# A change to a kernel

A Trainium2 kernel in raw Bass. Each change is traced through the code before it is run; then its result is given, and at the end why.

## The inputs

From the reference program:

~~~python
D_MODEL = 1024
BATCH = 1
SEQ = 512
DEPTH = 2
DEC_BATCH = 8
DEC_SEQ = 8
PAST_LEN = 4096
PAGE_SIZE = 128
N_MIXERS = 2
N_HGRN_LAYERS = (DEPTH + 1) // 2
N_S5_LAYERS = DEPTH // 2
HGRN_HEAD_DIM = 128
HGRN_HEADS = D_MODEL // HGRN_HEAD_DIM
HGRN_CHUNK = 32
S5_GROUP_CH = 16
S5_GROUPS = D_MODEL // S5_GROUP_CH
S5_STATE = 64
S5_DT_MIN = 1e-3
S5_DT_MAX = 1e-1
D_FF = 2816
MACARON_SCALE = 0.5
EPS = 1e-6
GATE_FLOOR = 1e-30
kernel_name = "hgrn2_s5_macaron_hybrid_step"
_drawn_inputs = setup_inputs
def setup_inputs(seed: int = 0) -> dict:
    key = jax.random.key(seed)
    ks = iter(jax.random.split(key, 32))
    f32 = jnp.float32
    def nrm(shape, scale):
        return jax.random.normal(next(ks), shape, f32) * scale
    def gain(shape):
        return 1.0 + nrm(shape, 0.02)
    D, F = D_MODEL, D_FF
    G, GC, P = S5_GROUPS, S5_GROUP_CH, S5_STATE
    H, K = HGRN_HEADS, HGRN_HEAD_DIM
    NA, NB = N_HGRN_LAYERS, N_S5_LAYERS
    return {
        "x_prompt": nrm((BATCH, SEQ, D), 1.0),
        "x_sample": nrm((DEC_BATCH, DEC_SEQ, D), 1.0),
        "state_hgrn": nrm((NA, DEC_BATCH, H, K, K), 0.3),
        "state_s5_re": nrm((NB, DEC_BATCH, G, P), 0.1),
        "state_s5_im": nrm((NB, DEC_BATCH, G, P), 0.1),
        "ln_ffn1": gain((DEPTH, D)),
        "ffn1_w_in": nrm((DEPTH, D, 2 * F), D ** -0.5),
        "ffn1_w_out": nrm((DEPTH, F, D), F ** -0.5),
        "ln_mix": gain((DEPTH, D)),
        "ln_ffn2": gain((DEPTH, D)),
        "ffn2_w_in": nrm((DEPTH, D, 2 * F), D ** -0.5),
        "ffn2_w_out": nrm((DEPTH, F, D), F ** -0.5),
        "hgrn_lb_logits": nrm((DEPTH, D), 0.1),
        "hgrn_w_in": nrm((NA, D, 4 * D), D ** -0.5),
        "hgrn_gnorm": gain((NA, K)),
        "hgrn_w_out": nrm((NA, D, D), D ** -0.5),
        "s5_a_re": -0.5 + nrm((NB, G, P), 0.01),
        "s5_a_im": jnp.pi * jnp.arange(P, dtype=f32) + nrm((NB, G, P), 0.01),
        "s5_log_dt": jax.random.uniform(next(ks), (NB, G), f32, math.log(S5_DT_MIN), math.log(S5_DT_MAX)),
        "s5_b_re": nrm((NB, G, P, GC), (2 * GC) ** -0.5),
        "s5_b_im": nrm((NB, G, P, GC), (2 * GC) ** -0.5),
        "s5_c_re": nrm((NB, G, GC, P), (2 * P) ** -0.5),
        "s5_c_im": nrm((NB, G, GC, P), (2 * P) ** -0.5),
        "s5_d": nrm((NB, D), 1.0),
        "s5_w_glu": nrm((NB, D, 2 * D), D ** -0.5),
        "ln_final": gain((D,)),
    }
def setup_inputs(seed=0):
    import zlib
    import numpy as np
    out = dict(_drawn_inputs(seed))
    spreads = {}
    factors = {'ln_ffn1': 3.681,
     'ln_ffn2': 5.747,
     'hgrn_gnorm': 15.982,
     's5_a_re': 16.727,
     's5_c_re': 24.504,
     's5_c_im': 24.648,
     'ln_final': 7.822}
    for name, (base, spread) in spreads.items():
        noise = np.random.default_rng([zlib.crc32(name.encode()), seed]).standard_normal(out[name].shape)
        drawn = base * np.exp(spread * noise) if base else spread * noise
        out[name] = __import__('jax').numpy.asarray(drawn.astype(out[name].dtype))
    for name, factor in factors.items():
        out[name] = (out[name] * factor).astype(out[name].dtype)
    return out
~~~

## The kernel

This version passes the check below. Parts that the changes do not touch are left out, as marked.

~~~python
from contextlib import ExitStack
import concourse.bass as bass
from concourse import mybir
F32 = mybir.dt.float32
F32R = mybir.dt.float32r
I32 = mybir.dt.int32
U8 = mybir.dt.uint8
ALU = mybir.AluOpType
ACT = mybir.ActivationFunctionType
D_MODEL = 1024
SEQ = 512
DEC_BATCH = 8
DEC_SEQ = 8
D_FF = 2816
HEADS = 8
GROUPS = 64
GROUP_CH = 16
# ... lines 18 to 20 left out
P = 128
SAMPLE = DEC_BATCH * DEC_SEQ
T = SEQ + SAMPLE
HALF = T // 2
T_PAD = SEQ + P
BANK = 512
NK = D_MODEL // P
CHUNKS = SEQ // P
# ... lines 29 to 32 left out
LIFT = 8
BLOCKS = T // LIFT
PROMPT_BLOCKS = SEQ // LIFT
ST = GROUPS // 2
ST_CT = ST // NK
G_CT = GROUPS // NK
UNIT = NK * 2 * P
# ... lines 40 to 42 left out
        self.kind, self.name, self.pairs, self.kt, self.cols = kind, name, pairs, kt, cols
        self.size = kt * cols * P
        self.pair0, self.tile0 = at["pair"], at["tile"]
# ... lines 46 to 51 left out
    at = {"pair": 0, "tile": 0}
# ... lines 53 to 67 left out
        self.eng, self.sem, self.base, self.n = eng, sem, 0, 0
# ... lines 69 to 77 left out
        done, self.base, self.n = self.n, self.base + self.n, 0
        return done
def build_trunk(nc, x_prompt, x_sample, state_hgrn, state_s5_re, state_s5_im, ln_ffn1, ffn1_w_in, ffn1_w_out,
# ... lines 81 to 83 left out
    PH, END = phases()
    place = {"at": nc.sbuf_base + (-nc.sbuf_base) % 64}
    limit = nc.sbuf_usable_end
    def sb(name, shape, dt=F32, at=None):
        size = 1 if dt == U8 else 4
        for n in shape[1:]:
            size *= n
        size += -size % 32
        where = place["at"] if at is None else at
        if at is None:
            place["at"] += size
        assert where + size <= limit, (name, where + size, limit)
        return nc.alloc_sbuf_tensor_at(name, shape, dt, offset=where)
    x = sb("x", [P, NK, T])
    h_at = place["at"]
    h_hi = sb("h_hi", [P, NK, T], F32R)
    h_lo = sb("h_lo", [P, NK, T], F32R)
    w_raw = [sb(f"w_raw{j}", [P, UNIT]) for j in range(2)]
    w_hi = [sb(f"w_hi{j}", [P, UNIT], F32R) for j in range(2)]
    w_lo = [sb(f"w_lo{j}", [P, UNIT], F32R) for j in range(2)]
# ... lines 104 to 106 left out
    ident = sb("ident", [P, P])
    ones = sb("ones", [P, P])
    eps_t = sb("eps_t", [P, 1])
    table = sb("table", [P, 1])
    rows_rs = sb("rows_rs", [P, CHUNKS + 1])
# ... lines 112 to 127 left out
    t_a = sb("t_a", [P, T])
# ... lines 129 to 132 left out
    lam_c = sb("lam_c", [P, 3, ST])
    lam_sc = sb("lam_sc", [P, 24, ST])
# ... lines 135 to 138 left out
    b_blk = sb("b_blk", [P, 2, ST_CT, 2 * GROUP_CH])
    c_in = sb("c_in", [P, 2, 2, STATE])
    c_t = sb("c_t", [P, 2, ST_CT, GROUP_CH])
    start_at = place["at"]
    b_pow = sb("b_pow", [P, 2, ST_CT, LIFT * GROUP_CH])
    c_pow = sb("c_pow", [P, 2, ST_CT, (LIFT + 1) * GROUP_CH])
    p_t1 = sb("p_t1", [P, ST_CT * (LIFT + 1) * GROUP_CH])
# ... lines 146 to 152 stand in the diff
    sq_rows = sb("sq_rows", [P, CHUNKS + 1, D_MODEL], at=g_at + 4 * F_GROUPS[0] * T)
    rs_diag = sb("rs_diag", [P, CHUNKS + 1, P], at=t_at + 8 * T)
# ... lines 155 to 214 left out
    y_rows = sb("y_rows", [P, CHUNKS + 1, D_MODEL], at=g_at)
    vec_rows = sb("vec_rows", [P, P], at=start_at)
    lam_in = sb("lam_in", [P, P], at=start_at + 4 * P)
    m_i = [sb(f"m_i{n}", [P, P], I32, at=mask_at + 4 * P * n) for n in range(4)]
    m_f = [sb(f"m_f{n}", [P, P], F32, at=mask_at + 4 * P * (4 + n)) for n in range(4)]
# ... lines 220 to 226 stand in the diff
        return ctx.enter_context(nc.semaphore(name))
    with ctx:
# ... lines 229 to 234 stand in the diff
        diag_done = sem("diag_done")
        vec_in = sem("vec_in")
        lam_ld = sem("lam_ld")
        consts = sem("consts")
        masks_made = sem("masks_made")
        vec_full = sem("vec_full")
        vec_done = sem("vec_done")
        dt_done = sem("dt_done")
        w_dma = [sem(f"w_dma{j}") for j in range(2)]
        w_hi_done = [sem(f"w_hi_done{j}") for j in range(2)]
        w_ready = [sem(f"w_ready{j}") for j in range(2)]
        full = [sem(f"full{s}") for s in range(2)]
        free = [sem(f"free{s}") for s in range(2)]
        x_full = sem("x_full")
        x_read = sem("x_read")
# ... lines 250 to 253 left out
        norm_full = sem("norm_full")
        sd_done = sem("sd_done")
# ... lines 256 to 270 left out
        kz_done = sem("kz_done")
        wb_st_done = sem("wb_st_done")
        wc_st_done = sem("wc_st_done")
        kz_st_done = sem("kz_st_done")
        wi_st_done = sem("wi_st_done")
# ... lines 276 to 336 left out
        up_at, at = {}, 0
# ... lines 338 to 343 left out
        NORMS = [(COL["ln_ffn1"], 0), (COL["ln_mix"], 1), (COL["ln_ffn2"], 2), (COL["ln_ffn1"] + NK, 3),
                 (COL["ln_mix"] + NK, None), (COL["ln_ffn2"] + NK, 4), (COL["ln_final"], None)]
        MAKES = {("down", ("ffn1_0", 1)): 1, ("hgrn_out", ("hgrn", 0)): 2, ("down", ("ffn2_0", 1)): 3,
                 ("down", ("ffn1_1", 1)): 4, ("glu", ("s5", 0)): 5, ("down", ("ffn2_1", 1)): 6}
        PIECES = {("down", ("ffn1_0", 0)): 0, ("up", ("ffn1_0", 1)): NK // 2}
# ... lines 349 to 354 stand in the diff
            return flat[:, bass.ds(i * w, n * w)]
        def halves(ap):
            return ap.rearrange("p (h t) -> p h t", h=2)
        def pair(s):
# ... lines 359 to 367 stand in the diff
            return ap.rearrange("p (t n) -> p n t", t=LIFT)
        def back_bank(ct):
            return {NK - 2: 4, NK - 1: 6}.get(ct, 2)
        def turned_back(ct):
            return ps[:, back_bank(ct):back_bank(ct) + 2, 0:HALF]
# ... lines 373 to 375 left out
        def _(sp):
            def load_rows(dst, src):
                sp.dma_start(dst, src).then_inc(vec_in, 16)
# ... lines 379 to 404 left out
            def load_pair(ph, i):
                for j in range(2):
                    sp.wait_ge(w_ready[j], i + ph.pair0)
                    sp.wait_ge(begun, 1)
                    dst = w_raw[j][:, 0:ph.size].rearrange("p (a k c) -> p a k c", a=ph.cols, c=P)
                    src = w_source(ph, j, i)
                    if ph.cols == 2:
                        for a in range(2):
                            sp.dma_start(dst[:, a], src[a]).then_inc(w_dma[j], 16)
                    else:
                        for r in range(2):
                            k0, k1 = r * ph.kt // 2, (r + 1) * ph.kt // 2
                            sp.dma_start(dst[:, 0, k0:k1], src[0][:, k0:k1]).then_inc(w_dma[j], 16)
            def load_piece(ct):
# ... lines 419 to 421 left out
                for r, (b_d, c_d) in enumerate(((s5_b_re, s5_c_re), (s5_b_im, s5_c_im))):
                    b_v = b_d[0].rearrange("g p c -> (g p) c").rearrange("(a s q) c -> a q s c", s=ST_CT, q=P)
                    sp.dma_start(b_in[:, r], b_v[ct]).then_inc(pin, 16)
                    c_v = c_d[0].rearrange("g c p -> (g c) p").rearrange("(a q) p -> a q p", q=P)
                    for d in range(2):
                        sp.dma_start(c_in[:, r, d], c_v[ct]).then_inc(pin, 16)
# ... lines 428 to 440 stand in the diff
                sp.dma_start(wc[b][:], wc_d[ct]).then_inc(wy_ld[b], 16)
            def s_load(h, b):
# ... lines 443 to 451 left out
            for ph in PH:
# ... lines 453 to 467 left out
                elif makes_s5:
                    for i in range(ph.pairs):
                        load_pair(ph, i)
                        if i < NK // 2:
# ... lines 472 to 478 stand in the diff
                    sp.wait_ge(ssq_done, 4 * NK)
                    for r, s in enumerate((state_s5_re, state_s5_im)):
# ... lines 481 to 511 left out
            for c in range(CHUNKS + 1):
# ... lines 513 to 516 left out
                else:
                    sp.dma_start(y_sample.rearrange("b t d -> (b t) d"), y_rows[0:SAMPLE, c, :]).then_inc(y_st, 16)
# ... lines 519 to 525 stand in the diff
        def _(pool):
            nc.gpsimd.memset(ident[:], 0.0).then_inc(begun, 1)
            nc.gpsimd.memset(ones[:], 1.0).then_inc(consts, 1)
            nc.gpsimd.memset(eps_t[:], EPS).then_inc(consts, 1)
# ... lines 530 to 534 left out
            nc.gpsimd.memset(kz[:], 0.0).then_inc(s_st[0], 1)
            nc.gpsimd.memset(b_blk[:], 0.0).then_inc(s_st[1], 1)
# ... lines 537 to 544 left out
        def _(act):
            x_v, w = x_prompt[0].rearrange("(c p) d -> p c d", p=P), D_MODEL // 2
            act.dma_start(x_rows[:, 0:CHUNKS, 0:w], x_v[:, :, 0:w]).then_inc(x_in, 16)
            act.dma_start(x_rows[0:SAMPLE, CHUNKS, :], x_sample.rearrange("b t d -> (b t) d")).then_inc(x_in, 16)
            act.dma_start(x_rows[:, 0:CHUNKS, w:], x_v[:, :, w:]).then_inc(x_rest_in, 16)
            lam_rows = s5_a_re[0].rearrange("g p -> (g p)").rearrange("(s q) -> s q", q=P)
            act.dma_start(lam_in[0:ST, :], lam_rows).then_inc(lam_ld, 16)
            lam_rows = s5_a_im[0].rearrange("g p -> (g p)").rearrange("(s q) -> s q", q=P)
            act.dma_start(lam_in[ST:2 * ST, :], lam_rows).then_inc(lam_ld, 16)
            act.dma_start(dt_in[2 * ST:3 * ST, :], s5_log_dt[0].rearrange("(s g) -> s g", g=2)).then_inc(lam_ld, 16)
            def split(ph, j, i, prev, i_prev):
                if prev is not None:
                    if i_prev is None:
                        s, n = prev.last_use(j)
                        act.wait_ge(full[s], n)
                    elif prev.kind == "glu":
                        for s in range(2):
                            act.wait_ge(full[s], i_prev * 2 + (prev.tile0 + j + 1))
                    elif prev.cols == 2:
                        act.wait_ge(full[1], i_prev * 2 + (prev.tile0 + j + 1))
                    else:
                        act.wait_ge(full[j], i_prev + (prev.tile0 + 1))
                act.wait_ge(w_dma[j], i * 32 + (ph.pair0 * 32 + 32))
                nc.scalar.activation(w_hi[j][:, 0:ph.size], w_raw[j][:, 0:ph.size], ACT.Copy).then_inc(w_hi_done[j], 1)
# ... lines 569 to 582 left out
            def norm_tile(r, m, taken):
                gain, fill = NORMS[r]
                act.wait_ge(*taken)
                if r:
                    act.wait_ge(ssq_done, m + (r - 1) * NK)
                act.wait_ge(begun, 1)
                if fill is not None:
                    nc.scalar.activation(cols(h_hi, m), cols(x, m), ACT.Copy, scale=vec[:, bass.ds(m + gain, 1)])\
                        .then_inc(h_hi_done, 1)
                if r:
                    nc.scalar.activation(sq[:], cols(x, m), ACT.Square).then_inc(sq_done, 1)
                if r == len(NORMS) - 1:
                    nc.scalar.activation(cols(y_n, m), cols(x, m), ACT.Copy, scale=vec[:, bass.ds(m + gain, 1)])\
                        .then_inc(yn_done, 1)
            def root(r):
                act.wait_ge(norm_full, r + 1)
                nc.scalar.activation(halves(sq[:]), ps[:, 4:6, 0:HALF], ACT.Sqrt, scale=1.0 / D_MODEL, bias=eps_t[:])\
                    .then_inc(sd_done, 1)
            act.wait_ge(vec_full, 1)
            nc.scalar.activation(vec[:, 0:NVEC], ps[:, 0, 0:NVEC], ACT.Copy).then_inc(vec_done, 1)
            act.wait_ge(vec_done, 1)
            def square_rows(c):
                n = P if c < CHUNKS else SAMPLE
# ... lines 606 to 625 stand in the diff
                ins = nc.scalar.activation(rs_diag[0:n, c, 0:n], ident[0:n, 0:n], ACT.Copy, scale=rows_rs[0:n, c:c + 1])
            ins.then_inc(diag_done, 1)
            def take_rstd():
                act.wait_ge(norm_full, 1)
                nc.scalar.activation(rstd[:, 0:SEQ], ps[:, 4, :], ACT.Copy)
                nc.scalar.activation(rstd[:, SEQ:T], ps[:, 5, 0:SAMPLE], ACT.Copy).then_inc(sd_done, 1)
            def c_piece(ct):
# ... lines 633 to 637 left out
                nc.scalar.activation(o[STATE:P], v[STATE:P, :, 1], ACT.Copy).then_inc(ct_done, 1)
            def store_c(ct):
                act.wait_ge(cpart_done, ct + 1)
                act.wait_ge(begun, 1)
                act.dma_start(wc_d[ct].rearrange("p r s q -> p (r s) q"),
                              c_pow[:, :, :, GROUP_CH:].rearrange("p r s q -> p (r s) q")).then_inc(wc_st_done, 16)
            def store_b_and_taps(ct):
                act.wait_ge(bl_full, ct + 1)
                act.wait_ge(wb_st_done, ct * 16)
                for q in range(2):
                    ins = nc.scalar.activation(wb_st[:, q].rearrange("p s q -> p (s q)"), ps[:, 4 + q, :], ACT.Copy)
                ins.then_inc(wbst_done, 1)
                act.wait_ge(wbst_done, ct + 1)
# ... lines 651 to 664 stand in the diff
                def unit(i, j, last=False):
                    u = i * 2 + (base + j)
                    t = i * 2 + (ph.tile0 + j)
                    piece = ct0 is not None and not last
# ... lines 669 to 675 left out
                    act.wait_ge(free[0], t + 1)
                    act.wait_ge(g_full, u)
                    nc.scalar.activation(t_s[:], t_a[:], ACT.Silu).then_inc(silu_done, 1)
                    act.wait_ge(g_full, u + 1)
                    act.wait_ge(begun, 1)
                    nc.scalar.activation(cols(g_hi, i * 2 + j), t_g[:], ACT.Copy).then_inc(g_hi_done, 1)
# ... lines 682 to 691 left out
            def lift_in(i, j):
# ... lines 693 to 695 left out
                nc.scalar.activation(u_in[j][:], lifted(cols(x, m)), ACT.Copy,
                                     scale=vec[:, bass.ds(m + NORMS[4][0], 1)]).then_inc(u_in_done, 1)
# ... lines 698 to 706 left out
            def take_places(i, j):
                act.wait_ge(t2_full, i * 2 + (j + 1))
                o = u_lift[:, bass.ds(i * (2 * G_CT) + j * G_CT, G_CT), :].rearrange("p g n -> p (g n)")
                nc.scalar.activation(halves(o), ps[:, 6:8, 0:HALF], ACT.Copy).then_inc(t2_read, 1)
# ... lines 711 to 720 left out
            def ffn_down(n, ph):
                r = MAKES.get((ph.kind, ph.name))
                ct0 = PIECES.get((ph.kind, ph.name))
# ... lines 724 to 750 left out
            def hgrn(n_ph, ph):
# ... lines 752 to 760 left out
                def take_turned(m, bank_done, dst, done):
# ... lines 762 to 765 left out
                    nc.scalar.activation(dst[:].rearrange("p c q -> p (c q)"), turned_both, ACT.Copy).then_inc(done, 1)
                def own_values(m):
# ... lines 768 to 770 left out
                    for s in range(DEC_BATCH // 2):
                        ins = nc.scalar.activation(v_seq[0:SAMPLE, s, :], v_tok[0:SAMPLE, CHUNKS, :], ACT.Copy,
                                                   scale=own_half[0:SAMPLE, s:s + 1])
                    ins.then_inc(vseq_done, 1)
                def decayed(m, b, turn):
                    act.wait_ge(s_ld[b], turn * 16 + 16)
                    act.wait_ge(s_st[b], turn * 32 + 1)
# ... lines 778 to 782 left out
                def squares(m):
# ... lines 784 to 787 left out
                    nc.scalar.activation(sq[:, SEQ:T], ps[:, 4, 0:SAMPLE], ACT.Square).then_inc(osq_done, 1)
# ... lines 789 to 792 left out
                def o_high(head):
                    if head is not None:
                        act.wait_ge(og_done, head + 1)
                        act.wait_ge(begun, 1)
                        nc.scalar.activation(cols(o_hi, head), ssq[:], ACT.Copy).then_inc(o_hi_done, 1)
                def step(n, b, m, turn, before, last=False):
# ... lines 799 to 810 left out
                    if before is not None:
                        head_root(before)
# ... lines 813 to 819 stand in the diff
                    if n is not None:
                        if last:
                            split(PH[n_ph + 1], 0, 0, ph, None)
# ... lines 823 to 842 left out
            def s5(n, ph):
                act.wait_ge(norm_full, 5)
# ... lines 845 to 869 left out
                def z_high(ct):
                    act.wait_ge(t3_full, ct + 1)
                    nc.scalar.activation(halves(z_hi[:, ct]), turned_back(ct), ACT.Copy).then_inc(z_hi_done, 1)
# ... lines 873 to 910 left out
            nc.scalar.activation(y_rs[0:SAMPLE, CHUNKS:CHUNKS + 1], ps[0:SAMPLE, 4, CHUNKS:CHUNKS + 1], ACT.Sqrt,
                                 scale=1.0 / D_MODEL, bias=eps_t[0:SAMPLE]).then_inc(rms_root, 1)
# ... lines 913 to 919 left out
        def _(dve):
            link = Chain(dve, dve_link)
            V = nc.vector
            def norm_tile(r, m):
                gain, fill = NORMS[r]
                if fill is not None:
                    dve.wait_ge(h_hi_done, m + (fill * NK + 1))
                    V.scalar_tensor_tensor(out=cols(h_lo, m), in0=cols(x, m), scalar=vec[:, bass.ds(m + gain, 1)],
                                           in1=f32(cols(h_hi, m)), op0=ALU.mult, op1=ALU.subtract).then_inc(h_ready, 1)
                if r:
                    dve.wait_ge(ssq_done, m + (r - 1) * NK)
                    dve.wait_ge(sq_done, m + ((r - 1) * NK + 1))
                    V.tensor_tensor(ssq[:], ssq[:], sq[:], ALU.add).then_inc(ssq_done, 1)
            def rest(ph, j, i):
                dve.wait_ge(w_hi_done[j], i + (ph.pair0 + 1))
                n = ph.size
                V.tensor_tensor(w_lo[j][:, 0:n], w_raw[j][:, 0:n], f32(w_hi[j][:, 0:n]), ALU.subtract)\
                    .then_inc(w_ready[j], 1)
# ... lines 938 to 945 left out
            def clear_ssq(r):
                dve.wait_ge(norm_full, r)
                V.memset(ssq[:], 0.0).then_inc(ssq_zero, 1)
                dve.wait_ge(ssq_zero, r)
            def reciprocal(r):
                dve.wait_ge(sd_done, r + 1)
                if r:
                    V.reciprocal(rstd[:], sq[:]).then_inc(rstd_done, 1)
# ... lines 954 to 975 stand in the diff
            def bounds():
                a0, a1 = vec[:, COL["lb"]:COL["lb"] + NK], vec[:, COL["lb"] + NK:COL["lb"] + 2 * NK]
# ... lines 978 to 1003 left out
            def make_masks():
# ... lines 1005 to 1014 stand in the diff
                link(V.tensor_tensor(v, differ, m_f[1][:], ALU.mult))
                link(V.tensor_tensor(masks[:, 0, :], query, key, ALU.is_equal))
                link(V.tensor_copy(masks_s[:, 0, :], masks[0:SAMPLE, 0, 0:SAMPLE]))
                link(V.tensor_scalar(m_f[2][:], v, float(DEC_SEQ), None, ALU.is_lt))
                for n, half in enumerate(HALVINGS):
                    link(V.tensor_scalar(m_f[3][:], v, float(half), None, ALU.is_ge))
                    link(V.tensor_copy(masks[:, n + 1, :], m_f[3][:]))
                    if n + 1 < SAMPLE_LEVELS:
                        link(V.tensor_tensor(masks_s[:, n + 1, :], m_f[3][0:SAMPLE, 0:SAMPLE],
                                             m_f[2][0:SAMPLE, 0:SAMPLE], ALU.mult))
            def row(k):
                return lam_sc[:, k, :]
# ... lines 1027 to 1033 stand in the diff
                link(exp_of(row(0), ST))
            def lambda_bar():
# ... lines 1036 to 1185 left out
            def ffn_up(n, ph):
                base = up_at[ph.name]
                ct0 = PIECES.get((ph.kind, ph.name))
                if (ph.kind, ph.name) in READS:
                    reciprocal(READS[(ph.kind, ph.name)])
                def unit(i, j, last=False):
# ... lines 1192 to 1194 left out
                    if ct0 is not None and not last:
                        if j == 0:
                            b_part(i + ct0)
# ... lines 1198 to 1204 stand in the diff
                    dve.wait_ge(free[1], t + 1)
                    dve.wait_ge(silu_done, u + 1)
# ... lines 1207 to 1210 left out
                first = 0
                if ph is PH[0]:
# ... lines 1213 to 1230 left out
                    first = 5
                if ph.name == ("ffn1_1", 0):
# ... lines 1233 to 1247 left out
                    unit(3, 1)
                    decay_table()
                    first = 4
                link.settle()
                at, per = link.base, PIECE_LINKS if ct0 is not None else 0
                if ct0 is not None:
                    for j in range(2):
                        unit(0, j)
                    assert link.n == per
                    link.n = 0
                    first = 1
                if first < ph.pairs - 1:
                    with dve.Fori(first, ph.pairs - 1) as i:
# ... lines 1261 to 1270 left out
            def down(n, ph):
                r = MAKES.get((ph.kind, ph.name))
                ct0 = PIECES.get((ph.kind, ph.name))
# ... lines 1274 to 1278 left out
                if r == 4:
                    link(V.memset(band[:], 0.0))
                    V.memset(band[:, P - GROUP_CH:P], 1.0).then_inc(band_done, 1)
                scale = 1.0 if ph.kind == "hgrn_out" else 0.5
                def unit(i, j, last=False):
# ... lines 1284 to 1293 left out
                    V.scalar_tensor_tensor(out=halves(cols(x, m)), in0=pair(j), scalar=scale, in1=halves(cols(x, m)),
                                           op0=ALU.mult, op1=ALU.add).then_inc(free[j], 1)
# ... lines 1296 to 1319 left out
            def hgrn(n_ph, ph):
# ... lines 1321 to 1324 left out
                def level(m, b, n):
# ... lines 1326 to 1354 left out
                    if n < SAMPLE_LEVELS:
                        ins = V.copy_predicated(score[0:SAMPLE, SEQ:T], masks_s[:, n, :],
                                                ps[0:SAMPLE, 6 + n % 2, 0:SAMPLE])
# ... lines 1358 to 1364 stand in the diff
                    V.tensor_scalar(f_t[:], f_t[:], GATE_FLOOR, None, ALU.max)
                    V.tensor_scalar(k_t[b][:], k_t[b][:], lb_c[:, bass.ds(n, 1)], None, ALU.mult).then_inc(gates_done, 1)
                def chain(m, b, turn):
# ... lines 1368 to 1370 left out
                    for c in range(1, CHUNKS):
                        decay = e_t[:, 560 + c:561 + c]
                        out = s_chunk[:, c, :] if c < CHUNKS - 1 else s_end[b][:]
                        if c == CHUNKS - 1:
                            dve.wait_ge(s_st[b], turn * 32 + 1)
# ... lines 1376 to 1380 left out
                def tail(m, b):
# ... lines 1382 to 1391 left out
                    V.scalar_tensor_tensor(out=ssq[:, SEQ:T], in0=ps[:, 4, 0:SAMPLE], scalar=gn,
                                           in1=s_g[b][:, SEQ:T], op0=ALU.mult, op1=ALU.mult).then_inc(on_done, 1)
                def invert(head, quarter):
                    if head is not None:
                        dve.wait_ge(osd_done, head + 1)
                        at = slice(quarter * T // 4, (quarter + 1) * T // 4)
                        V.reciprocal(o_rs[:, at], sq[:, at]).then_inc(inv_done, 1)
# ... lines 1399 to 1403 left out
                def o_rest(head):
                    if head is not None:
                        dve.wait_ge(o_hi_done, head + 1)
                        V.tensor_tensor(cols(o_lo, head), ssq[:], f32(cols(o_hi, head)), ALU.subtract).then_inc(o_ready, 1)
# ... lines 1408 to 1488 left out
            def s5(n, ph):
# ... lines 1490 to 1564 left out
                def unit(i, j, last=False):
# ... lines 1566 to 1570 left out
                    dve.wait_ge(free[1], t + 1)
                    V.tensor_tensor(halves(t_a[:]), pair(0), halves(t_s[:]), ALU.mult).then_inc(free[0], 1)
                    dve.wait_ge(free[0], t + 1)
                    x_m = cols(x, m).rearrange("p (n t) -> p n t", t=LIFT)
                    V.tensor_tensor(x_m, x_m, placed(t_a[:]), ALU.add).then_inc(gs_done, 1)
# ... lines 1576 to 1587 left out
            V.reciprocal(y_rs[0:SAMPLE, CHUNKS:CHUNKS + 1], y_rs[0:SAMPLE, CHUNKS:CHUNKS + 1]).then_inc(rms_done, 1)
# ... lines 1589 to 1595 left out
        def _(pe):
            M = nc.tensor
            def turn(out, t, n=P, w=P):
                return M.transpose(out, t, ident[0:n, 0:n])
            def sum_tokens(r):
# ... lines 1601 to 1609 left out
                for h in range(2):
                    ins = M.matmul(ps[:, 4 + h, 0:HALF], ones[:], ssq[:, h * HALF:(h + 1) * HALF], start=True, stop=True)
                ins.then_inc(norm_full, 1)
# ... lines 1613 to 1628 stand in the diff
            def tokens(m):
                b = 4 + 2 * (m % 2)
                if m >= 2:
                    pe.wait_ge(x_read, m - 1)
                for c in range(CHUNKS):
                    turn(ps[:, b, c * P:(c + 1) * P], x_rows[:, c, m * P:(m + 1) * P])
                turn(ps[:, b + 1, 0:SAMPLE], x_rows[0:SAMPLE, CHUNKS, m * P:(m + 1) * P], SAMPLE).then_inc(x_full, 1)
            pe.wait_ge(consts, 3)
            pe.wait_ge(x_in, 32)
# ... lines 1638 to 1663 stand in the diff
                def before(k):
                    pe.wait_ge(h_ready, fill * NK + k + 1)
# ... lines 1666 to 1668 left out
            def ffn_up(ph):
                first = reads_norm(ph) if (ph.kind, ph.name) in READS else None
                ct0 = PIECES.get((ph.kind, ph.name))
                def pair_of(i, j0=0, first=None, piece=ct0 is not None):
                    if piece:
# ... lines 1674 to 1680 stand in the diff
                pair_of(0, int(ph is PH[0]), first)
                if ct0 is None:
# ... lines 1683 to 1694 left out
            def b_turned(ct):
                pe.wait_ge(bpart_done, ct + 1)
                pe.wait_ge(wbst_done, ct)
                for r in range(2):
                    for st in range(ST_CT):
                        ins = turn(ps[:, 4 + r, st * P:(st + 1) * P], b_pow[:, r, st])
                ins.then_inc(bl_full, 1)
# ... lines 1702 to 1714 stand in the diff
            def blocks_first(i, j, early=True):
                pe.wait_ge(u_in_done, i * 2 + (j + 1))
                if j or not isinstance(i, int) or i:
# ... lines 1718 to 1729 left out
            def down(ph):
                ct0 = PIECES.get((ph.kind, ph.name))
# ... lines 1732 to 1769 left out
            def hgrn(ph):
# ... lines 1771 to 1843 left out
                def step(n, b, m, last=False):
                    first = reads_norm(ph) if isinstance(n, int) and n == 0 else None
# ... lines 1846 to 1848 left out
                    done = 0
# ... lines 1850 to 2038 left out
~~~

## The check

Each version is built for the chip and then run in the instruction-level simulator with its race detector on. The run must end, and the outputs must be finite and agree with the reference within bounds. A version can fail by a data race, a semaphore race, a deadlock, NaN or inf, wrong values, a read of memory that it has not written, or a refusal by the build. The simulator fills memory that was never written with NaN and refuses most reads of bytes that still belong to an earlier tile.

## Change 1, to the kernel above

~~~diff
--- before.py
+++ after.py
@@ -146,7 +146,7 @@
     p_t2 = sb("p_t2", [P, ST_CT * (LIFT + 1) * GROUP_CH])
     mask_at = place["at"]
     wb_st = sb("wb_st", [P, 2, ST_CT, P])
-    kz = sb("kz", [2 * GROUP_CH, ST_CT, (2 * LIFT - 1) * GROUP_CH])
+    kz = sb("kz", [P, (2 * LIFT - 1) * GROUP_CH])
     ffn_end = place["at"]
     assert place["at"] <= limit
     x_rows = sb("x_rows", [P, CHUNKS + 1, D_MODEL], at=g_at)
@@ -220,7 +220,7 @@
     ps = nc.alloc_psum_tensor("ps", [P, 8, BANK], F32)
     wb_d = nc.dram_tensor("wb_d", (NK, P, 2, ST_CT, P), F32).ap()
     wc_d = nc.dram_tensor("wc_d", (NK, P, 2, ST_CT, P), F32).ap()
-    kz_d = nc.dram_tensor("kz_d", (NK, 2, GROUP_CH, ST_CT, (2 * LIFT - 1) * GROUP_CH), F32).ap()
+    kz_d = nc.dram_tensor("kz_d", (NK, G_CT, GROUP_CH, (2 * LIFT - 1) * GROUP_CH), F32).ap()
     wi_d = nc.dram_tensor("wi_d", (NK, P, G_CT, P), F32).ap()
     ctx = ExitStack()
     def sem(name):
@@ -229,6 +229,8 @@
         begun = sem("begun")
         x_in = sem("x_in")
         x_rest_in = sem("x_rest_in")
+        first_high = sem("first_high")
+        first_low = sem("first_low")
         rows_sq = sem("rows_sq")
         rows_root = sem("rows_root")
         rows_done = sem("rows_done")
@@ -349,6 +351,8 @@
         READS = {("up", ("ffn1_0", 0)): 0, ("hgrn_in", ("hgrn", 0)): 1, ("up", ("ffn2_0", 0)): 2,
                  ("up", ("ffn1_1", 0)): 3, ("up", ("ffn2_1", 0)): 5}
         Y_BANK = [6, 0, 2, 4, 6]
+        SPARE = 3
+        BROADCAST = 2
         def cols(t, i, n=1):
             flat = t[:].rearrange("p a b -> p (a b)")
             w = t.shape[2]
@@ -359,9 +363,11 @@
             return ps[:, 2 * s:2 * s + 2, 0:HALF]
         def f32(ap):
             return ap.bitcast(F32)
+        def first_read(ph, i):
+            return (ph.kind, ph.name) in READS and isinstance(i, int) and i == 0
         skip_row = lam_sc[:, 16, :]
-        skip_eq = lam_sc[:, 17:19, :].rearrange("p k s -> p (k s)").rearrange("p (s c) -> p s c", c=GROUP_CH)
-        skip_d = lam_sc[:, 0:2, :].rearrange("p k s -> p (k s)").rearrange("p (s c) -> p s c", c=GROUP_CH)
+        skip_eq = lam_sc[:, 17, 0:GROUP_CH]
+        skip_d = lam_sc[:, 0, 0:GROUP_CH]
         def lifted(ap):
             return ap.rearrange("p (n t) -> p t n", t=LIFT)
         def placed(ap):
@@ -428,13 +434,12 @@
             def matrices_stored():
                 sp.wait_ge(wb_st_done, 16 * NK)
                 sp.wait_ge(wc_st_done, 16 * NK)
-                sp.wait_ge(kz_st_done, 32 * NK)
+                sp.wait_ge(kz_st_done, 16 * NK)
             def spread_taps(ct):
                 for t in range(LIFT):
                     at = (LIFT - 1 - t) * GROUP_CH
-                    for g in range(2):
-                        dst = wi_d[ct, t * GROUP_CH:(t + 1) * GROUP_CH].rearrange("c (s g) q -> g c s q", g=2)[g]
-                        sp.dma_start(dst, kz_d[ct, g, :, :, at:at + P]).then_inc(wi_st_done, 16)
+                    src = kz_d[ct, :, :, at:at + P].rearrange("g c q -> c g q")
+                    sp.dma_start(wi_d[ct, t * GROUP_CH:(t + 1) * GROUP_CH], src).then_inc(wi_st_done, 16)
             def load_y_matrices(ct):
                 b = ct % 2
                 sp.dma_start(wi[b][:], wi_d[ct]).then_inc(wy_ld[b], 16)
@@ -472,7 +477,7 @@
                             load_piece(i + PIECES[(ph.kind, ph.name)])
                 elif ph.kind == "glu":
                     load_pair(ph, 0)
-                    sp.wait_ge(wi_st_done, 256 * NK)
+                    sp.wait_ge(wi_st_done, 128 * NK)
                     sp.dma_start(wb[0][:], wb_d[0]).then_inc(wb_ld[0], 16)
                     load_y_matrices(0)
                     sp.dma_start(wb[1][:], wb_d[1]).then_inc(wb_ld[1], 16)
@@ -519,7 +524,7 @@
             sp.wait_ge(y_st, 16 * (CHUNKS + 1))
             sp.wait_ge(f_st, 64)
             matrices_stored()
-            sp.wait_ge(wi_st_done, 256 * NK)
+            sp.wait_ge(wi_st_done, 128 * NK)
             for b in range(2):
                 sp.wait_ge(s_st[b], 32 * HEADS // 2 + 1)
         @block.gpsimd
@@ -606,20 +611,26 @@
                 act.wait_ge(x_rest_in, 16)
                 nc.scalar.activation(sq_rows[0:n, c, :], x_rows[0:n, c, :], ACT.Square,
                                      accum_out=rows_rs[0:n, c:c + 1]).then_inc(rows_sq, 1)
-            for m in range(NK):
-                if m == 2:
-                    split(PH[0], 0, 0, None, None)
-                if m == 5:
-                    split(PH[0], 1, 0, None, None)
+            def first_split():
+                act.wait_ge(w_dma[0], 32)
+                for a, done in enumerate((first_high, w_hi_done[0])):
+                    at = slice(a * UNIT // 2, (a + 1) * UNIT // 2)
+                    nc.scalar.activation(w_hi[0][:, at], w_raw[0][:, at], ACT.Copy).then_inc(done, 1)
+            for m in range(2):
                 norm_tile(0, m, (x_read, m + 1))
-                if 1 <= m <= CHUNKS + 1:
-                    square_rows(m - 1)
-                if m == CHUNKS + 1:
-                    act.wait_ge(rows_sq, CHUNKS + 1)
-                    nc.scalar.activation(rows_rs[:, 0:CHUNKS], rows_rs[:, 0:CHUNKS], ACT.Sqrt, scale=1.0 / D_MODEL,
-                                         bias=eps_t[:])
-                    nc.scalar.activation(rows_rs[0:SAMPLE, CHUNKS:], rows_rs[0:SAMPLE, CHUNKS:], ACT.Sqrt,
-                                         scale=1.0 / D_MODEL, bias=eps_t[0:SAMPLE]).then_inc(rows_root, 1)
+            square_rows(0)
+            first_split()
+            for m in range(2, NK):
+                norm_tile(0, m, (x_read, m + 1))
+                if 4 <= m < 6:
+                    square_rows(m - 3)
+            split(PH[0], 1, 0, None, None)
+            for c in range(3, CHUNKS + 1):
+                square_rows(c)
+            act.wait_ge(rows_sq, CHUNKS + 1)
+            nc.scalar.activation(rows_rs[:, 0:CHUNKS], rows_rs[:, 0:CHUNKS], ACT.Sqrt, scale=1.0 / D_MODEL, bias=eps_t[:])
+            nc.scalar.activation(rows_rs[0:SAMPLE, CHUNKS:], rows_rs[0:SAMPLE, CHUNKS:], ACT.Sqrt, scale=1.0 / D_MODEL,
+                                 bias=eps_t[0:SAMPLE]).then_inc(rows_root, 1)
             act.wait_ge(rows_done, 1)
             for c in range(CHUNKS + 1):
                 n = P if c < CHUNKS else SAMPLE
@@ -651,14 +662,11 @@
                 act.wait_ge(begun, 1)
                 act.dma_start(wb_d[ct], wb_st[:]).then_inc(wb_st_done, 16)
                 act.wait_ge(tap_full, ct + 1)
-                act.wait_ge(kz_st_done, ct * 32)
-                nc.scalar.activation(kz[:, :, P - GROUP_CH:],
-                                     ps[0:2 * GROUP_CH, 6, :].rearrange("p (s q) -> p s q", q=P), ACT.Copy)\
-                    .then_inc(kz_done, 1)
+                act.wait_ge(kz_st_done, ct * 16)
+                nc.scalar.activation(kz[:, P - GROUP_CH:], ps[:, 6, 0:P], ACT.Copy).then_inc(kz_done, 1)
                 act.wait_ge(kz_done, ct + 1)
                 act.wait_ge(begun, 1)
-                for g in range(2):
-                    act.dma_start(kz_d[ct, g], kz[GROUP_CH * g:GROUP_CH * (g + 1)]).then_inc(kz_st_done, 16)
+                act.dma_start(kz_d[ct].rearrange("g c q -> (g c) q"), kz[:]).then_inc(kz_st_done, 16)
             def ffn_up(n, ph):
                 base = up_at[ph.name]
                 ct0 = PIECES.get((ph.kind, ph.name))
@@ -813,7 +821,7 @@
                     if m is not None:
                         act.wait_ge(wb_st_done, 16 * NK)
                         act.wait_ge(wc_st_done, 16 * NK)
-                        act.wait_ge(kz_st_done, 32 * NK)
+                        act.wait_ge(kz_st_done, 16 * NK)
                         take_turned(m, vt_full, v_tok, vtok_done)
                     if last:
                         project_f(n, b)
@@ -954,22 +962,32 @@
                     dve.wait_ge(rstd_done, r)
             def scaled(dst, s):
                 return V.tensor_tensor(halves(dst), pair(s), halves(rstd[:]), ALU.mult)
-            for m in range(NK + 1):
-                if m < NK:
-                    b = 4 + 2 * (m % 2)
-                    dve.wait_ge(x_full, m + 1)
-                    V.tensor_copy(x[:, m, 0:SEQ], ps[:, b, :])
-                    V.tensor_copy(x[:, m, SEQ:T], ps[:, b + 1, 0:SAMPLE]).then_inc(x_read, 1)
-                if m:
-                    norm_tile(0, m - 1)
-                if m == 3:
-                    rest(PH[0], 0, 0)
-                if m == 6:
-                    rest(PH[0], 1, 0)
-                if m == NK - 1:
-                    dve.wait_ge(rows_root, 1)
-                    V.reciprocal(rows_rs[:, 0:CHUNKS], rows_rs[:, 0:CHUNKS])
-                    V.reciprocal(rows_rs[0:SAMPLE, CHUNKS:], rows_rs[0:SAMPLE, CHUNKS:]).then_inc(rows_done, 1)
+            def take_tokens(m):
+                b = 4 + 2 * (m % 2)
+                dve.wait_ge(x_full, m + 1)
+                V.tensor_copy(x[:, m, 0:SEQ], ps[:, b, :])
+                V.tensor_copy(x[:, m, SEQ:T], ps[:, b + 1, 0:SAMPLE]).then_inc(x_read, 1)
+            def first_rest():
+                for a, (high, low) in enumerate(((first_high, first_low), (w_hi_done[0], w_ready[0]))):
+                    at = slice(a * UNIT // 2, (a + 1) * UNIT // 2)
+                    dve.wait_ge(high, 1)
+                    V.tensor_tensor(w_lo[0][:, at], w_raw[0][:, at], f32(w_hi[0][:, at]), ALU.subtract).then_inc(low, 1)
+            take_tokens(0)
+            for m in range(1, 3):
+                take_tokens(m)
+                norm_tile(0, m - 1)
+            take_tokens(3)
+            take_tokens(4)
+            first_rest()
+            for m in range(5, NK):
+                take_tokens(m)
+                norm_tile(0, m - 3)
+            for m in range(NK - 3, NK):
+                norm_tile(0, m)
+            rest(PH[0], 1, 0)
+            dve.wait_ge(rows_root, 1)
+            V.reciprocal(rows_rs[:, 0:CHUNKS], rows_rs[:, 0:CHUNKS])
+            V.reciprocal(rows_rs[0:SAMPLE, CHUNKS:], rows_rs[0:SAMPLE, CHUNKS:]).then_inc(rows_done, 1)
             dve.wait_ge(lam_ld, 48)
             V.tensor_copy(lam_in[2 * ST:3 * ST].rearrange("s (g p) -> s g p", g=2),
                           dt_in[2 * ST:3 * ST].unsqueeze(2).to_broadcast([ST, 2, STATE])).then_inc(dt_done, 1)
@@ -1005,10 +1023,9 @@
                 dve.wait_ge(consts, 8)
                 link(V.tensor_tensor(own_half[:], own_seq[:, 0:DEC_BATCH // 2], own_seq[:, DEC_BATCH // 2:], ALU.add))
                 halved = lam_sc[:, 0:2, :].rearrange("p k s -> p (k s)")
-                of_group = ident[:].rearrange("p (s g c) -> p s g c", g=2, c=GROUP_CH)
                 link(V.tensor_tensor(halved, ident[:, 0:P // 2], ident[:, P // 2:P], ALU.add))
                 link(V.tensor_tensor(skip_row, halved[:, 0:2 * GROUP_CH], halved[:, 2 * GROUP_CH:], ALU.add))
-                link(V.tensor_tensor(skip_eq, of_group[:, :, 0], of_group[:, :, 1], ALU.add))
+                link(V.tensor_tensor(skip_eq, skip_row[:, 0:GROUP_CH], skip_row[:, GROUP_CH:], ALU.add))
                 query, key, differ, v = m_i[0][:], m_i[1][:], m_i[2][:], m_f[0][:]
                 link(V.tensor_tensor(differ, query, key, ALU.bitwise_xor))
                 link(V.tensor_tensor(m_f[1][:], query, key, ALU.is_gt))
@@ -1027,7 +1044,7 @@
             a_re, a_im, dt = (lam_c[:, k, :] for k in range(3))
             def step_sizes():
                 dve.wait_ge(vec_full, 2)
-                link(V.tensor_copy(lam_c[:].rearrange("p k s -> p (k s)"), ps[:, 7, 0:3 * ST]))
+                link(V.tensor_copy(lam_c[:].rearrange("p k s -> p (k s)"), ps[:, 5, P:P + 3 * ST]))
                 link(exp_of(dt, ST))
                 link(V.tensor_tensor(row(0), a_re, dt, ALU.mult))
                 link(V.tensor_tensor(row(1), a_im, dt, ALU.mult))
@@ -1198,7 +1215,7 @@
                         else:
                             c_part(i + ct0)
                     dve.wait_ge(full[0], t + 1)
-                    scaled(t_a[:], 0).then_inc(free[0], 1)
+                    scaled(t_a[:], SPARE if first_read(ph, i) and j else 0).then_inc(free[0], 1)
                     dve.wait_ge(full[1], t + 1)
                     scaled(t_b[:], 1).then_inc(free[1], 1)
                     dve.wait_ge(g_ready, u)
@@ -1358,7 +1375,7 @@
                     ins.then_inc(sc_read, 1)
                 def take(dst, s, n, k):
                     dve.wait_ge(full[s], n * 2 + (ph.tile0 + k + 1))
-                    scaled(dst, s).then_inc(free[s], 1)
+                    scaled(dst, SPARE if first_read(ph, n) and (s, k) == (0, 1) else s).then_inc(free[s], 1)
                 def gates(n, b):
                     dve.wait_ge(sig_done, n * 2 + 2)
                     link(V.tensor_scalar(f_t[:], f_t[:], lb_c[:, bass.ds(n, 1)], lb[:, bass.ds(n, 1)], ALU.mult, ALU.add))
@@ -1613,16 +1630,22 @@
             def product(ph, j, a, i, hi, lo, before=None, part=None):
                 k0, k1 = part or (0, ph.kt)
                 s, t = (a, i * 2 + (ph.tile0 + j)) if ph.cols == 2 else (j, i + ph.tile0)
+                spare = first_read(ph, i) and (j, a) == (1, 0)
+                b = SPARE if spare else s
                 if k0 == 0:
-                    pe.wait_ge(w_ready[j], i + (ph.pair0 + 1))
-                    pe.wait_ge(free[s], t)
+                    if ph is PH[0] and (j, a) == (0, 0) and isinstance(i, int):
+                        pe.wait_ge(first_low, 1)
+                    else:
+                        pe.wait_ge(w_ready[j], i + (ph.pair0 + 1))
+                    if not spare:
+                        pe.wait_ge(free[s], t)
                 for k in range(k0, k1):
                     if before is not None:
                         before(k)
                     at = (a * ph.kt + k) * P
                     for n, (w, v) in enumerate(((w_hi, hi), (w_hi, lo), (w_lo, hi))):
                         for h in range(2):
-                            ins = M.matmul(ps[:, 2 * s + h, 0:HALF], w[j][:, at:at + P], v[:, k, h * HALF:(h + 1) * HALF],
+                            ins = M.matmul(ps[:, 2 * b + h, 0:HALF], w[j][:, at:at + P], v[:, k, h * HALF:(h + 1) * HALF],
                                            start=k == 0 and n == 0, stop=k == ph.kt - 1 and n == 2)
                 if k1 == ph.kt:
                     ins.then_inc(full[s], 1)
@@ -1638,26 +1661,26 @@
             tokens(0)
             pe.wait_ge(vec_in, 7 * 16)
             turn(ps[:, 0, 0:NVEC], vec_rows[0:NVEC, :], NVEC).then_inc(vec_full, 1)
-            for m in range(1, NK - 2):
+            for m in range(1, NK - 1):
                 if m == NK // 2:
                     pe.wait_ge(x_rest_in, 16)
                 tokens(m)
             pe.wait_ge(vec_done, 1)
             for m in range(NK):
-                if m < 2:
-                    tokens(NK - 2 + m)
                 for a in range(2):
                     product(PH[0], 0, a, 0, h_hi, h_lo, lambda k: pe.wait_ge(h_ready, k + 1), (m, m + 1))
-                if m == NK - 2:
-                    pe.wait_ge(diag_done, 1)
-                    pe.wait_ge(x_read, NK - 1)
-                    for c in range(CHUNKS):
-                        M.matmul(ps[:, 4, c * P:(c + 1) * P], ones[:], rs_diag[:, c, :], start=True, stop=True)
-                    M.matmul(ps[:, 5, 0:SAMPLE], ones[0:SAMPLE, :], rs_diag[0:SAMPLE, CHUNKS, 0:SAMPLE],
-                             start=True, stop=True).then_inc(norm_full, 1)
-            pe.wait_ge(lam_ld, 48)
-            pe.wait_ge(dt_done, 1)
-            turn(ps[:, 7, 0:3 * ST], lam_in[0:3 * ST, :], 3 * ST).then_inc(vec_full, 1)
+                if m == 0:
+                    tokens(NK - 1)
+            pe.wait_ge(x_read, NK)
+            def broadcast_rows():
+                pe.wait_ge(diag_done, 1)
+                for c in range(CHUNKS):
+                    M.matmul(ps[:, 4, c * P:(c + 1) * P], ones[:], rs_diag[:, c, :], start=True, stop=True)
+                M.matmul(ps[:, 5, 0:SAMPLE], ones[0:SAMPLE, :], rs_diag[0:SAMPLE, CHUNKS, 0:SAMPLE],
+                         start=True, stop=True).then_inc(norm_full, 1)
+                pe.wait_ge(lam_ld, 48)
+                pe.wait_ge(dt_done, 1)
+                turn(ps[:, 5, P:P + 3 * ST], lam_in[0:3 * ST, :], 3 * ST).then_inc(vec_full, 1)
             def reads_norm(ph):
                 r = READS[(ph.kind, ph.name)]
                 fill = NORMS[r][1]
@@ -1674,7 +1697,12 @@
                         c_turned(i + ct0)
                     for j in range(j0, 2):
                         for a in range(2):
-                            product(ph, j, a, i, h_hi, h_lo, first if (j, a) == (0, 0) else None)
+                            if j0 and a == 0:
+                                product(ph, j, a, i, h_hi, h_lo, None, (0, BROADCAST))
+                                broadcast_rows()
+                                product(ph, j, a, i, h_hi, h_lo, None, (BROADCAST, NK))
+                            else:
+                                product(ph, j, a, i, h_hi, h_lo, first if (j, a) == (0, 0) else None)
                     if piece:
                         b_turned(i + ct0)
                         taps(i + ct0)
@@ -1702,13 +1730,14 @@
             def taps(ct):
                 pe.wait_ge(cpart_done, ct + 1)
                 pe.wait_ge(kz_done, ct)
+                strips = [slice(2 * GROUP_CH * st, 2 * GROUP_CH * (st + 1)) for st in range(ST_CT)]
                 def tap(r, st):
-                    return M.matmul(ps[0:2 * GROUP_CH, 6, st * P:(st + 1) * P], b_blk[:, r, st], c_pow[:, r, st, 0:P],
-                                    start=r == 0 and st == 0, stop=r == 1 and st == ST_CT - 1)
+                    return M.matmul(ps[strips[st], 6, 0:P], b_blk[:, r, st], c_pow[:, r, st, 0:P],
+                                    start=r == 0, stop=r == 1)
                 for st in range(ST_CT):
                     tap(0, st)
-                first = ps[0:2 * GROUP_CH, 6, :].rearrange("p (s q) -> p s q", q=P)[:, :, 0:GROUP_CH]
-                M.matmul(first, skip_row, skip_d, start=False, stop=False)
+                for st in range(ST_CT):
+                    M.matmul(ps[strips[st], 6, 0:GROUP_CH], ident[:, strips[st]], skip_d, start=False, stop=False)
                 for st in range(ST_CT):
                     ins = tap(1, st)
                 ins.then_inc(tap_full, 1)
~~~

### Trace

1. Hunks in order.
- `kz` goes from [32, 4, 240] to [P, 240], and `ffn_end` drops. `kz_d` becomes (NK, G_CT, 16, 240).
- Semaphores `first_high` and `first_low` are new. So are `SPARE = 3` (banks 6, 7), `BROADCAST = 2` and `first_read`. `skip_eq` and `skip_d` become [P, 16].
- SP: `kz_st_done` total 16*NK, `spread_taps` one DMA per t, `wi_st_done` total 128*NK.
- ACT: the opening loop is reordered, unit 0's split runs in halves, and `kz` is copied from `ps[:, 6, 0:P]` and stored by one DMA. The hgrn wait follows.
- DVE: the opening is reordered, `first_rest` is added, `skip_eq` is rebuilt, `step_sizes` reads bank 5, and `unit` and `take` may read slot 3.
- PE: `product` may write slot 3 and waits on `first_low`. The tokens are reordered, `broadcast_rows` sits inside a product, and taps go to four 32-partition strips.

2. Taps. `b_blk[:, r, st]` is [128, 32], and the output is `ps[32st:32st+32, 6, 0:128]`. Each strip is one quadrant. `start=r == 0` clears bank 6 in that quadrant only, as the Trainium skill's PSUM page states, so four open groups do not disturb each other. The skip matmul has lhsT `ident[:, strips[st]]` and rhs [128, 16], giving rows 32st.. of `skip_d`. It adds onto columns whose bits tap(0, st) set, and tap(1, st) adds afterwards. `skip_row[p, q]` is 1 where p%32 == q, so the sum of its halves is 1 where p%16 == c, as the diagonal term needs. The line that fills `skip_d` is left out.

3. Layout. Output partition 32st + 16g + c is group 2st+g, channel c, which is `(g c)` of `kz_d`. The copy lands in columns 112..239, leaving 0..111 to the pool's memset. In `spread_taps`, src is [16, 8, 128] and dst `wi_d[ct, 16t:16t+16]` is [16, 8, 128]. At t=0 the start is 112, and 112+128 = 240. At t=7 the start is 0. Both fit. Old group order `(s g)` equals the new g.

4. Counts. There is one `kz` store per ct, so 16 each. ACT waits `ct * 16` before reuse, and the totals are 16*NK = 128. `wi_st_done` gets 8*16 = 128 per ct, matching both changed waits. The four printed totals agree.

5. Opening order, a possible deadlock? ACT does norm tiles 0 and 1, `square_rows(0)`, then `first_split` (needs `w_dma[0]` at 32), then norm tiles 2..7, each after `x_read` m+1. DVE takes tokens 0..4 and norm tiles 0 and 1 before `first_rest`. Those norm tiles need `h_hi_done` 1 and 2, supplied by ACT's first loop. `first_rest` needs only `first_high` and `w_hi_done[0]`. PE's tokens(m) needs `x_read` m-1: tokens(6) needs 5, and takes 0..4 precede `first_rest`. `square_rows(0)` waits for `x_rest_in`, a DMA. PE's product at m=0 needs `first_low`, then `h_ready` 1. tokens(7) follows and needs `x_read` 6, which DVE gives at take 5 without PE product work. DVE take 7 needs tokens(7), after the m=0 products. The a=1 product waits `w_ready[0]` 1, the second half of `first_rest`, which precedes take 5. There is no cycle.

6. Halves. UNIT is NK*2*P, so half is NK*P: exactly the a=0 tiles. (a*kt+k)*P at a=0 ends at 1024, inside the `first_low` half. For a=1 the full wait applies. `w_hi_done[0]` and `w_ready[0]` still go up by one.

7. DVE tile order. Norm tiles run 0, 1, then 2..4 after takes 5..7, then 5..7. `h_ready` rises in m order, matching PE's `k + 1` waits.

8. Banks for phase 0. `pe.wait_ge(x_read, NK)` stands before anything writes banks 6, 7 through SPARE, so tokens(7) in those banks has been read. tokens(6), in 4 and 5, has been read too before the broadcast.

9. Bank 5. The sample matmul increments `norm_full`. After `lam_ld` and `dt_done`, PE transposes into `ps[:, 5, P:P+96]`. ACT's `take_rstd`, released by the same `norm_full`, reads bank 4 and then `ps[:, 5, 0:SAMPLE]`. Columns differ, but bank and quadrants match, and neither printed wait orders the transpose with that read. `dt_done` comes from DVE before `norm_full` matters. The PSUM page counts such a pair as a collision if simultaneous. The short transpose likely runs during the 512-column read of bank 4, so actual overlap is not certain. DVE's `step_sizes` read may also meet it. This is a possible fault A-side risk of type B, not a settled one.

10. Do writer and reader of slot 3 agree? The PE line is `spare = first_read(ph, i) and (j, a) == (1, 0)`, and `first_read` is true for any READS phase when i is the Python integer 0. `ffn_up` on PE calls `pair_of(0, int(ph is PH[0]), first)` for each phase. So for ("up", ("ffn2_0", 0)) the j=1, a=0 product goes to banks 6, 7.

11. The DVE side for the same phase: `scaled(t_a[:], SPARE if first_read(ph, i) and j else 0)`. Is unit 0 called with an integer? In DVE `ffn_up`, `first = 0`; it becomes 5 only for PH[0] and 4 only for ("ffn1_1", 0). ("ffn2_0", 0) is neither. It is not in PIECES, so `ct0` is None and the block calling `unit(0, j)` is skipped. Then `if first < ph.pairs - 1:` opens `dve.Fori(first, ph.pairs - 1)` from 0. There i is a loop value, which the `isinstance(i, int)` tests treat as distinct from an integer. `first_read` is False, and the traced body reads slot 0 on every trip, trip 0 included.

12. Running ffn2_0 by hand from tile0 = t0. PE: j0a0 goes to banks 0, 1, `full[0]` t0+1. j0a1 goes to banks 2, 3. j1a0 goes to banks 6, 7, `full[0]` t0+2. j1a1 goes to banks 2, 3. DVE trip 0, j=0 reads banks 0, 1, `free[0]` t0+1. At j=1 it waits `full[0]` t0+2, then reads banks 0, 1 again, still holding tile 0's product. PE's next write there, i=1 j=0, waits `free[0]` t0+2, so nothing races and nothing hangs. `t_a` is tile 0's gate where tile 1's was needed, so Silu and the product for the second hidden tile are wrong but finite. Slot 3 is never read.

13. The same holds for ("ffn2_1", 0). PH[0] and ("ffn1_1", 0) have unrolled starts, so integers are plausible there. In hgrn, `take` matches by n; its calling lines are left out.

14. Size of the error: one 128-row hidden tile of 22 uses a wrong gate in two layers, with `ln_ffn2` gains near 5.7. That enters x directly through `down`, well beyond rounding.

15. Weighing: the slot mismatch is certain on every schedule and gives finite wrong values. The bank 5 overlap of step 9 would be met earlier if the detector counts it, but it depends on timing. The forecast is wrong values, with a data race as the second possibility.

Verdict before the run: it gives wrong values (chance of passing: 5 in 100).

### Result

The version failed with a data race.

~~~text
PsumBankConflict: PSUM bank conflict (core 0): Activation READ(ps) and the earlier PE WRITE(ps) both use PSUM bank 5, partitions 0-31, and nothing orders them: the earlier instruction is PE instruction #155 and engine Activation is only synchronized with PE instructions through #154.
Prior Instruction I-7609 :  PE Matmult wait:S[dt_done]>=1 out=[dt.float32@ps_set+2688:[[4096, 128], [1, 96]]] in=[dt.float32@ident_61_set:[[128, 96], [1, 96]], dt.float32@lam_in_161_set:[[128, 96], [1, 128]]] start_tensor_calc=True stop_tensor_calc=True is_transpose=True tile_size=(128, 128) tile_position=(0, 0)  update:S[vec_full]++1
Current Instruction I-1457 : ACT Activation out=[dt.float32@rstd_58_set+512:[[576, 128], [1, 64]]] in=[dt.float32@ps_set+2560:[[4096, 128], [1, 64]], 0, 1, 0] func=ActivationFunctionType.Copy  update:S[sd_done]++1
~~~

## Trying a fix

Step 9 found it: PE #155, the `lam_in` transpose raising `vec_full`, against `take_rstd`'s 64-column read, synchronized only through #154 (`norm_full`). PE must wait for `sd_done` 1. The slot mismatch of steps 10 to 13 is mended too, by running DVE's unit 0 with integers.

~~~diff
--- before.py
+++ after.py
@@ -1268,5 +1268,5 @@
                 link.settle()
                 at, per = link.base, PIECE_LINKS if ct0 is not None else 0
-                if ct0 is not None:
+                if ct0 is not None or first == 0 and (ph.kind, ph.name) in READS:
                     for j in range(2):
                         unit(0, j)
@@ -1681,4 +1681,5 @@
                 pe.wait_ge(lam_ld, 48)
                 pe.wait_ge(dt_done, 1)
+                pe.wait_ge(sd_done, 1)
                 turn(ps[:, 5, P:P + 3 * ST], lam_in[0:3 * ST, :], 3 * ST).then_inc(vec_full, 1)
             def reads_norm(ph):
~~~

The transpose, and DVE's later `step_sizes` read, now follow ACT's bank 5 read. ACT reached that read knowing PE only through #154, so the wait should close no cycle. Peeled units add no links, since `per` is 0, and both FFN2 reads should use slot 3. Remaining risks are left-out users of banks 5 to 7 and the hgrn calls of `take`, which the first fault may have hidden. Chance of passing: 75 in 100.

The patched version passed the check.

The pass confirms that the wait closes the reported pair, and the peel brought no fault; the slot repair was not tested alone, and the patched version was not run on a chip. The patch cures the reported fault, and since PE issues in order, the rest of its product also stands behind ACT's read. "PE must wait for `sd_done` 1" is too strong, since a transpose issued before the `norm_full` increment would also be covered by ACT's wait. That placement would also need DVE's `step_sizes` read ordered after the sample matmul's write to bank 5, and the call of `step_sizes` is in left-out lines.

## Why change 1 failed

The deciding rule is the Trainium skill's PSUM page: two engines must be kept apart by bank and quadrant, not by address, so disjoint columns do not help. Before the change the transpose wrote bank 7, while `take_rstd` read only banks 4 and 5.

A chip has the same missing order. If the accesses overlap, the page gives `PSUM_COLLISION`, with colliding reads mostly returning wrong data.

The trace in hindsight. Step 9 found the exact pair, then called it "a possible fault" because "actual overlap is not certain". Step 15 ranked it second since "it depends on timing". The check needs only missing order, which was already visible: `take_rstd` waits on nothing later than `norm_full`. The pair also lies in phase 0, long before ffn2_0. Step 9's remark that `dt_done` comes "before `norm_full` matters" closes nothing, since the transpose is issued after that increment either way. Its remark that DVE's `step_sizes` read "may also meet it" is false if it means the transpose: `dve.wait_ge(vec_full, 2)` puts that read after the transpose. If it means ACT's read, the order turns on where `step_sizes` is called, which is left out.

Steps 10 to 12 name a second fault, which the printed code supports and step 13 extends to ffn2_1: PE writes slot 3 for integer 0, while DVE's `Fori` from 0 reads slot 0. The run stopped too early to show it. In the patched version the widened condition calls `unit(0, j)` with an integer for both phases, so the two sides agree.

To carry over. When a PSUM access is placed after the increment that releases another engine, look for an order between it and every access by that engine to the same bank and quadrant, even at disjoint columns. An unordered pair like this one, a PE write and an ACT read, fails this check whether or not the timing makes the accesses meet.
